# A change to a kernel

A Trainium2 kernel in raw Bass. Each change is traced through the code before it is run; then its result is given, and at the end why.

## The inputs

From the reference program:

~~~python
D_MODEL = 1024
BATCH = 1
SEQ = 256
DEPTH = 2
NORM_EPS = 1e-6
GLA_HEADS = 4
GLA_DV = D_MODEL // 8
GLA_DK = GLA_DV // 2
GLA_LOWRANK = 16
GLA_TAU = 16.0
GLA_CHUNK = 64
NSA_HEADS = 8
NSA_KV_GROUPS = 2
NSA_HEAD_DIM = D_MODEL // 16
CMP_BLOCK = 32
CMP_STRIDE = 16
CMP_HIDDEN = 4 * NSA_HEAD_DIM
SEL_BLOCK = 64
N_SELECT = 8
WINDOW = 512
Q_BLOCK = 128
D_INNER = 2 * D_MODEL
SSM_HEAD_DIM = 64
SSM_HEADS = D_INNER // SSM_HEAD_DIM
SSM_GROUPS = 4
SSM_STATE = 128
CONV_K = 4
SSM_CHUNK = 64
CONV_CH = D_INNER + 2 * SSM_GROUPS * SSM_STATE
FFN_DENSE = ((8 * D_MODEL // 3 + 127) // 128) * 128
N_EXPERTS = 8
TOP_K = 2
FFN_EXPERT = 7 * D_MODEL // 2
N_EVEN = (DEPTH + 1) // 2
N_ODD = DEPTH // 2
HYB_SPLITS = (GLA_HEADS * GLA_DK, GLA_HEADS * GLA_DK, GLA_HEADS * GLA_DV, GLA_LOWRANK, GLA_HEADS * GLA_DV,
              NSA_HEADS * NSA_HEAD_DIM, 6 * NSA_KV_GROUPS * NSA_HEAD_DIM, 3 * NSA_HEADS)
HYB_IN = sum(HYB_SPLITS)
SSM_SPLITS = (D_INNER, CONV_CH, SSM_HEADS)
def setup_inputs(seed=0):
    out = dict(first_inputs(seed))
    for name, value in second_inputs(seed + 1).items():
        if name != "x":
            out[name + "_2"] = value
    return out
def setup_inputs(seed=0):
    import zlib
    import numpy as np
    out = dict(_drawn_inputs(seed))
    spreads = {}
    factors = {'gla_gk_bias': 5.545,
     'nsa_cmp_pe': 5.256,
     'dense_mod_b': 2.887,
     'ssm_conv_b': 4.995,
     'ssm_d': 3.194,
     'moe_mod_b': 2.681,
     'gdn_norm_g_2': 8.0,
     'ffn_conv_b_2': 8.0}
    for name, (base, spread) in spreads.items():
        noise = np.random.default_rng([zlib.crc32(name.encode()), seed]).standard_normal(out[name].shape)
        drawn = base * np.exp(spread * noise) if base else spread * noise
        out[name] = __import__('jax').numpy.asarray(drawn.astype(out[name].dtype))
    for name, factor in factors.items():
        out[name] = (out[name] * factor).astype(out[name].dtype)
    return out
~~~

## The kernel

This version passes the check below. Parts that the changes do not touch are left out, as marked.

~~~python
import numpy as np
import concourse.bass as bass
from concourse import mybir
from concourse.alu_op_type import AluOpType as ALU
from contextlib import ExitStack, contextmanager
F32 = mybir.dt.float32
R32 = mybir.dt.float32r
AF = mybir.ActivationFunctionType
AX = mybir.AxisListType
D = 1024
T = 256
KC = 8
# ... lines 13 to 76 left out
    def up(self, event=None):
        self.n += self.by
        if event is not None:
            self.book.value[self.name, event] = self.n
        return self.sem, self.by
    def mark(self, event):
        self.book.value[self.name, event] = self.n
    def at(self, event):
        if self.book.counting:
            return self.sem, self.book.value.get((self.name, event), 1)
        return self.sem, self.book.value[self.name, event]
    def now(self):
        return self.sem, self.n
class Done:
    def then_inc(self, *sem):
        return self
DONE = Done()
NOTHING = (None, 0)
class Engine:
    def __init__(self, e):
        self.e, self.passed = e, {}
    def wait_ge(self, sem, n):
        if n > self.passed.get(sem, 0):
            self.passed[sem] = n
            if self.e:
                self.e.wait_ge(sem, n)
    def matmul(self, o, lhsT, rhs, start=True, stop=True, skip=False):
        return self.e.matmul(o, lhsT, rhs, start=start, stop=stop, skip_group_check=skip) if self.e else DONE
    def transpose(self, o, i, ident):
        n = i.shape[0]
        return self.e.transpose(o, i, ident[0:n, 0:n]) if self.e else DONE
    def activation(self, o, i, f, **kw):
        return self.e.activation(o, i, f, **kw) if self.e else DONE
    def table(self):
        return self.e.preload_act_table_set("natural_log_exp_and_others") if self.e else DONE
    def tensor_tensor(self, o, a, b, op):
        return self.e.tensor_tensor(o, a, b, op) if self.e else DONE
    def tensor_scalar(self, o, a, s1, op0, s2=None, op1=None):
        if not self.e:
            return DONE
# ... lines 117 to 122 stand in the diff
        return self.e.tensor_reduce(o, i, AX.X, op, negate=negate) if self.e else DONE
    def reciprocal(self, o, i):
        return self.e.reciprocal(o, i) if self.e else DONE
    def scan(self, o, a, b):
        return self.e.tensor_tensor_scan(o, a, b, 0.0, ALU.mult, ALU.add) if self.e else DONE
    def bn_stats(self, o, i):
        return self.e.bn_stats(o, i) if self.e else DONE
    def bn_aggr(self, o, i):
        return self.e.bn_aggr(o, i) if self.e else DONE
    def memset(self, o, v):
        return self.e.memset(o, v) if self.e else DONE
    def dma_start(self, o, i):
        return self.e.dma_start(o, i) if self.e else DONE
    def scatter_rows(self, o, rows, i):
        return self.e.indirect_dma_start(o, bass.IndirectOffsetOnAxis(ap=rows, axis=0), i, None) if self.e else DONE
    def gather_rows(self, o, i, rows):
        return self.e.indirect_dma_start(o, None, i, bass.IndirectOffsetOnAxis(ap=rows, axis=0)) if self.e else DONE
    def sem_inc(self, sem, n):
        return self.e.sem_inc(sem, n) if self.e else DONE
# ... lines 142 to 157 left out
    def __init__(self, i, t, was, signal=None, landed=NOTHING):
        self.i, self.t, self.was, self.landing, self.landed = i, t, was, signal, landed
# ... lines 160 to 164 left out
        self.now = [None] * len(self.tensors)
        self.next = 0
    def take(self, key, i=None):
        if i is None:
            i, self.next = self.next, (self.next + 1) % len(self.tensors)
        was = self.book.left.get((self.name, self.now[i]), NOTHING)
        assert self.book.counting or self.now[i] is None or was is not NOTHING, (self.now[i], key)
        self.now[i] = key
        self.book.place[self.name, key] = i
        return Place(i, self.tensors[i], was, self.landings[i] if self.landings else None)
    def of(self, key):
        i = self.book.place.get((self.name, key), 0) if self.book.counting else self.book.place[self.name, key]
        landed = self.landings[i].at(key) if self.landings else NOTHING
        return Place(i, self.tensors[i], NOTHING, None, landed)
    def leave(self, key, signal):
        self.book.left[self.name, key] = signal.now()
# ... lines 181 to 186 left out
    def take(self, key):
        i = self.numbers[self.k % len(self.numbers)]
        self.k += 1
        return self.ring.take(key, i)
# ... lines 191 to 209 left out
    def __init__(self, key, of, ks, cs, last, home=None, apart=0):
        self.apart = apart
        self.key, self.of, self.ks, self.cs, self.last, self.home = key, of, ks, cs, last, home
# ... lines 213 to 221 left out
def row_units(key, width, c0, per, last=True):
# ... lines 223 to 235 left out
class Units:
    def __init__(self, S, name, units, size, stack=None, slots=None, buffers=None, depth=NUNIT):
# ... lines 238 to 240 left out
        self.S, self.name, self.units = S, name, list(units)
# ... lines 242 to 260 left out
    def split_hi(self, e, n):
        u, S = self.units[n], self.S
# ... lines 263 to 266 left out
        e.activation(self.view(self.hi, n), u.raw(s.t), AF.Copy).then_inc(*S.a.up((self.name, "hi", n)))
    def low_signal(self, n):
        return self.S.g if n in self.on_gpsimd else self.S.v
    def split_lo(self, e, n):
        u, S = self.units[n], self.S
# ... lines 272 to 281 left out
    def columns(self, e, n, hT, hTl, o, c0=0, w=128, ready=None, idle=0):
        hi, lo = self.parts(e, n)
        idle_products(self.S.c, e, o[:, 0:128], idle)
        for k in range(KC):
            if ready:
                e.wait_ge(*ready(k))
# ... lines 288 to 303 left out
        self.gen, self.pace, self.calls, self.count, self.done = gen(self), (1, 1), 0, 0, set()
# ... lines 305 to 319 left out
class Kit:
    def __init__(self, nc, io, cn, out):
        self.nc, self.io, self.cn, self.out = nc, io, cn, out
# ... lines 323 to 326 left out
        psum = [self.ctx.enter_context(nc.psum_tensor(f"ps{i}", [128, 512], F32)) for i in range(8)]
        self.psum = self.ring("psum", psum)
        self.banks = self.pool(range(8))
        slots = self.sb("slots", [128, NSLOT, SLOT])
        self.slot = [slots[:, i, :] for i in range(NSLOT)]
        self.slots = self.ring("slots", self.slot, "weights")
        self.K = {}
# ... lines 334 to 336 left out
    def sb(self, name, shape, stack=None, dt=F32):
        return (self.ctx if stack is None else stack).enter_context(self.nc.sbuf_tensor(name, list(shape), dt))
# ... lines 339 to 344 left out
    def put(self, at, name, shape, dt=F32):
        with self.above(at) as stack:
            return self.sb(name, shape, stack, dt)
    def event_signal(self, name, by=1):
        s = Signal(self.book, self.ctx.enter_context(self.nc.semaphore(name)), name, by)
        self.signals.append(s)
        return s
# ... lines 352 to 360 left out
        self.K[name] = self.sb("k_" + (as_ or name), [128, self.cn[name].shape[1]], stack)
# ... lines 362 to 371 left out
    def load(self, e, key, src, of, pieces=None, slots=None):
# ... lines 373 to 386 left out
def norm_scalar(c, e, S, ready):
    e.wait_ge(*c.first.g.at("eps"))
    e.table()
    for h in range(2):
        e.wait_ge(*ready[h])
        e.activation(c.xn[:, h, :], c.X[:, h, :], AF.Square, accum_out=c.ssq[:, h:h + 1]).then_inc(*S.a.up())
        e.wait_ge(*S.a.now())
        e.activation(c.rst[:, h:h + 1], c.ssq[:, h:h + 1], AF.Ln, scale=1.0 / D, bias=c.eps[:, :]).then_inc(*S.a.up())
# ... lines 395 to 402 left out
def turn_tensor(c, e, S, src, ready, idle=(0, 0)):
    e.wait_ge(*c.ident_landed.at("ident"))
    for n in range(4):
        h, k0 = n // 2, n % 2 * 4
        ps = c.banks.take((S.name, "turned", n))
# ... lines 408 to 410 left out
        e.wait_ge(*ready[n * len(ready) // 4])
# ... lines 412 to 423 left out
def modulated_vector(c, e, S, name, hT, hTl, h):
    s1, s2 = c.s12[name]
    e.wait_ge(*columns_ready(c, name))
    e.wait_ge(*S.t.at(("turned", 2 * h)))
    for j in (4 * h, 4 * h + 1):
        n, i0, k, hs, x = modulated_piece(c, j)
        ps = c.psum.of((S.name, "turned", n))
        for i in range(2):
            e.tensor_scalar(x[:, i, :], ps.t[:, (i0 + i) * 128:(i0 + i + 1) * 128], s1[:, k + i:k + i + 1], ALU.mult, s2[:, k + i:k + i + 1], ALU.add).then_inc(*S.v.up(("modulated", j)))
# ... lines 433 to 438 left out
def modulated_scalar(c, e, S, name, hT, h, own_first=False):
    s1, s2 = c.s12[name]
    e.wait_ge(*columns_ready(c, name))
    def high(j):
        n, i0, k, hs, x = modulated_piece(c, j)
        e.wait_ge(*(S.v if n % 2 == 0 else S.a).at(("modulated", j)))
        e.activation(hT[:, k:k + 2, hs], x, AF.Copy).then_inc(*S.a.up(("HT", j)))
    for j in (4 * h + 2, 4 * h + 3):
# ... lines 447 to 449 left out
        ps = c.psum.of((S.name, "turned", n))
        e.wait_ge(*S.t.at(("turned", n)))
        for i in range(2):
            e.activation(x[:, i, :], ps.t[:, (i0 + i) * 128:(i0 + i + 1) * 128], AF.Identity, scale=s1[:, k + i:k + i + 1], bias=s2[:, k + i:k + i + 1]).then_inc(*S.a.up(("modulated", j)))
# ... lines 454 to 456 left out
def turned_scalar(c, e, S, hT):
    for n in range(4):
        h, k0 = n // 2, n % 2 * 4
        ps = c.psum.of((S.name, "turned", n))
        e.wait_ge(*S.t.at(("turned", n)))
        e.activation(hT[:, k0:k0 + 4, h * 128:(h + 1) * 128], ps.t[:, :].rearrange("p (a t) -> p a t", t=128), AF.Copy).then_inc(*S.a.up(("HT", n)))
# ... lines 463 to 466 left out
        ps = c.psum.of((S.name, "turned", n))
# ... lines 468 to 470 left out
def project_tensor(c, e, S, U, hi, lo, first, tiles, ready, banks=None, begin=None, after=None):
    count = len(tiles)
    o = {}
    def one(n, h):
        u_hi, u_lo = U.parts(e, first + n)
        hs = slice(h * 128, (h + 1) * 128)
        for f, g in enumerate(tiles[n]):
# ... lines 478 to 481 left out
            e.wait_ge(*ready(g))
            for i in range(2):
                cs = slice(i * 512, (i + 1) * 512)
# ... lines 485 to 488 left out
            for i in range(2):
                cs = slice(i * 512, (i + 1) * 512)
# ... lines 491 to 516 left out
def project_quarters(c, e, S, U, hi, lo, first, tiles, ready, banks=None, begin=None, after=None, hold=2):
    count = len(tiles)
    o = {}
    def one(n, h, i):
        u_hi, u_lo = U.parts(e, first + n)
        hs, cs = slice(h * 128, (h + 1) * 128), slice(i * 512, (i + 1) * 512)
        for f, g in enumerate(tiles[n]):
            start, end = n == 0 and f == 0, n == count - 1 and g == tiles[n][-1]
            e.wait_ge(*ready(g))
# ... lines 526 to 561 left out
def gated_vector(c, e, S, U, name, then):
    g = c.gates[GATE_SLOT[name]]
    c.side_v.until((name, "rows"))
    e.wait_ge(*c.side.v.at(("gate", name)))
    e.wait_ge(*S.t.at(("turned", 3)))
    for h in range(2):
        for i in range(2):
            cs = slice(i * 512, (i + 1) * 512)
# ... lines 570 to 573 left out
            e.tensor_tensor(c.xn[:, h, cs], ps.t[:, :], g[:, cs], ALU.mult).then_inc(*S.v.up())
            c.psum.leave((S.name, U.name, "sum", h, i), S.v)
            e.wait_ge(*S.v.now())
            e.tensor_tensor(c.X[:, h, cs], c.X[:, h, cs], c.xn[:, h, cs], ALU.add).then_inc(*S.v.up(("X", h)))
    S.v.mark("gated")
def first(c):
    io, K, X, xn = c.io, c.K, c.X, c.xn
    S = c.first = Stage(c, "first")
    for n in ("causal", "tie", "iota", "before", "ident"):
        c.const(n)
    ones = c.ones = c.sb("ones", [128, 128])
# ... lines 585 to 598 left out
    parts["ln"] = [(f"ln{i}_{n}{l}", r128(io[f"ln{i}_{n}_2"][l])) for l in range(2) for i in (1, 2) for n in ("g", "b")]
    vec = c.vec = {}
    cols, count = {}, {}
    for block, ps in parts.items():
        count[block] = sum(s.shape[0] for _, s in ps)
        cols[block] = c.sb("v_" + block, [128, count[block]])
        at = 0
        for name, s in ps:
            vec[name] = cols[block][:, at:at + s.shape[0]]
            at += s.shape[0]
    now, later = ("c", "a", "m"), ("b", "g0", "f0", "h0", "g1", "f1", "h1", "ln")
    sc, sc_e = c.sb("sc", [128, KC]), c.sb("sc_e", [128, KC])
    c.ssq, c.rst, c.eps = c.sb("ssq", [128, 2]), c.sb("rst", [128, 2]), c.sb("eps", [128, 1])
    gates = c.gates = [c.put(4 * i, f"gate{i}", [128, D]) for i in range(3)]
    s12 = c.s12 = {}
    for i, n in enumerate(("hyb", "dense", "ssm", "moe")):
        s12[n] = [c.put(12 + i / 16 + j / 32, f"s{j + 1}_{n}", [128, KC]) for j in range(2)]
# ... lines 616 to 636 stand in the diff
        c.load(e, ("hyb_mod", 0), src(0, 0, 4), (4, D))
        c.load(e, ("hyb_mod", 1), src(0, 4, 4), (4, D))
        e.dma_start(X[:, :, :], io["x"][0].rearrange("(h p) d -> p h d", p=128)).then_inc(*x_landed.up("x"))
        c.load(e, ("hyb_mod", 2), src(1, 0, 4), (4, D))
        for (k, n), sig in zip(LATE, p3_landed):
            e.dma_start(p3[:, k:k + n, :], src(1, 4 + k, n)).then_inc(*sig.up("p3"))
        for n in ("causal", "tie", "iota", "before"):
            e.dma_start(K[n][:, :], c.cn[n]).then_inc(*const_landed.up("consts"))
    def rows_of(e, b):
        at = 0
        for _, s in parts[b]:
            e.dma_start(rows[b][at:at + s.shape[0], :], s).then_inc(*rows_landed[b].up("rows"))
            at += s.shape[0]
    def scalar(e):
        rows_of(e, "c")
# ... lines 652 to 658 stand in the diff
        n = count[b]
        e.wait_ge(*ps.was)
        e.wait_ge(*ident_landed.at("ident"))
        e.wait_ge(*rows_landed[b].at("rows"))
        e.transpose(ps.t[:, 0:n], rows[b][0:n, :], K["ident"]).then_inc(*S.t.up(("cols", b)))
    def turned(e, b):
        ps = c.psum.of(("cols", b))
# ... lines 666 to 698 stand in the diff
        e.tensor_scalar(sc_e[:, :], sc_e[:, :], 1.0, ALU.add).then_inc(*S.v.up())
        e.wait_ge(*S.v.now())
# ... lines 701 to 715 stand in the diff
                    x = p3[:, k - 4, :]
                else:
                    piece = ("hyb_mod", 2 * part + k // 4)
# ... lines 719 to 739 stand in the diff
    def jobs():
        for name, slot, third, which in SIDE:
# ... lines 742 to 748 stand in the diff
                free[2] = c.hyb.v.at("gated")
# ... lines 750 to 756 stand in the diff
            yield
            for n, (part, k) in enumerate(chunks):
                if n + 2 < len(chunks):
                    get(n + 2)
                yield
# ... lines 762 to 810 stand in the diff
            yield
            yield
            for n, (part, k) in enumerate(chunks):
# ... lines 814 to 832 stand in the diff
    c.side_gpsimd, c.side_vector, c.side_tensor = side_gpsimd, side_vector, side_tensor
    S.sync, S.tensor, S.vector, S.scalar, S.gpsimd = sync, tensor, vector, scalar, gpsimd
    return S
def hybrid(c):
    io, K, X, xn, vec, ones = c.io, c.K, c.X, c.xn, c.vec, c.ones
    F = c.first
    S = c.hyb = Stage(c, "hyb")
    v, a, t, g = S.v, S.a, S.t, S.g
    W = io["hyb_w_in"][0]
# ... lines 842 to 895 left out
    Sc = c.sb("cs", [128, 2, 8, 16], pg)
# ... lines 897 to 923 left out
    def gpsimd(e):
# ... lines 925 to 928 left out
        e.dma_start(onr[:, :], io["gla_out_norm"][0].partition_broadcast(128)).then_inc(*gla_landed.up("consts"))
# ... lines 930 to 940 left out
    def tile_tensor(e, n):
# ... lines 942 to 956 left out
        ps = bk1.take(("hyb_tile", n))
# ... lines 958 to 960 left out
        if C <= n < KV0:
# ... lines 962 to 965 left out
            e.transpose(ps.t[0:64, 0:32], pe_sb[:, j, :], K["ident"]).then_inc(*t.up(("pe", j)))
    def tile_scalar(e, n):
# ... lines 968 to 977 left out
        ps = c.psum.of(("hyb_tile", n))
        x = ps.t[:, 0:256]
        if QK <= n < QK + 2:
            e.wait_ge(*t.at(("tile", n)))
            e.activation(q2[:, n - QK, :], x, AF.Copy, scale=0.125).then_inc(*a.up(("q2", n - QK)))
        elif Q <= n < C:
            e.wait_ge(*t.at(("tile", n)))
            e.activation(qT[:, n - Q, :], x, AF.Copy, scale=0.125).then_inc(*a.up(("qT", n - Q)))
        elif n in (KV0, KV1):
            j = 0 if n == KV0 else 1
            e.wait_ge(*t.at(("tile", n)))
            e.activation(kb[j][:, :], x, AF.Copy).then_inc(*a.up(("kb", j)))
        elif n in (KV0 + 1, KV1 + 1):
# ... lines 991 to 994 left out
            e.activation(vT[j][:, :], x, AF.Copy).then_inc(*a.up(("vT", j)))
# ... lines 996 to 1003 left out
        ps = None if R <= n < QK or V <= n < Q else c.psum.of(("hyb_tile", n))
# ... lines 1005 to 1085 left out
    def gla_scalar(e, n):
        if n == Z:
            e.table()
        elif n == GATES:
# ... lines 1090 to 1094 left out
            e.activation(za[:, :, :], za[:, :, :], AF.Ln, bias=1.0).then_inc(*a.up("softplus"))
# ... lines 1096 to 1100 left out
        elif GATES + 2 <= n < GATES + 4:
            for f in (n - GATES - 2,):
                for i in range(4):
                    e.activation(Ee[:, f, i * 64:(i + 1) * 64], cum[:, f, i * 64:(i + 1) * 64], AF.Exp, scale=-1.0 / 16, bias=be[:, f, i:i + 1]).then_inc(*a.up("Ee"))
    def norm_heads_scalar(e):
        sq, og8 = AT[:, :, :, :].rearrange("p g a v -> p (g a) v"), Og[:, :, :, :].rearrange("p h a v -> p (h a) v")
        e.wait_ge(*v.at(("Og", 1, 1)))
        for i in range(8):
            e.activation(sq[:, i, :], og8[:, i, :], AF.Square, accum_out=vs[:, i:i + 1]).then_inc(*a.up())
        e.wait_ge(*a.now())
        e.activation(vs[:, :], vs[:, :], AF.Ln, scale=1.0 / 128, bias=c.eps[:, :]).then_inc(*a.up())
        e.wait_ge(*a.now())
        e.activation(vs[:, :], vs[:, :], AF.Exp, scale=-0.5).then_inc(*a.up("gla_rst"))
    def scale_heads_scalar(e):
        og8 = Og[:, :, :, :].rearrange("p h a v -> p (h a) v")
        e.wait_ge(*a.at("gla_rst"))
        for i in range(8):
            e.activation(og8[:, i, :], og8[:, i, :], AF.Copy, scale=vs[:, i:i + 1]).then_inc(*a.up("Ogn"))
# ... lines 1119 to 1122 left out
    def gla_vector(e, n):
        if n == Z:
# ... lines 1125 to 1127 left out
            for f in range(2):
                e.tensor_scalar(zb[:, f, :], ps.t[:, f * 256:(f + 1) * 256], vec["gk_bias"][:, f:f + 1], ALU.add).then_inc(*v.up("zb"))
# ... lines 1130 to 1182 left out
        ps = bk1.take(("hyb_vb", j))
# ... lines 1184 to 1189 left out
        ps = c.psum.of(("hyb_vb", j))
# ... lines 1191 to 1194 left out
        ps = bk1.take("hyb_gt")
# ... lines 1196 to 1201 left out
        ps = c.psum.of("hyb_gt")
# ... lines 1203 to 1219 left out
        ps = bk2.take(("nsa_hx", j))
# ... lines 1221 to 1227 left out
    def hidden_scalar(e, j):
        ps = c.psum.of(("nsa_hx", j))
        e.wait_ge(*t.at(("hx", j)))
        e.wait_ge(*v.at("zb"))
        e.activation(hx[:, j, :], ps.t[0:30, 0:256], AF.Copy).then_inc(*a.up(("hx", j)))
        c.psum.leave(("nsa_hx", j), a)
    def turn_hidden_tensor(e):
        ps = bk2.take("nsa_hid")
# ... lines 1236 to 1242 left out
        ps = c.psum.of("nsa_hid")
# ... lines 1244 to 1270 left out
        ps = bk2.take("nsa_kcT")
# ... lines 1272 to 1278 left out
        ps = bk2.take("nsa_vct")
# ... lines 1280 to 1285 left out
        ps = c.psum.of("nsa_kcT")
# ... lines 1287 to 1289 left out
        ps = c.psum.of("nsa_vct")
# ... lines 1291 to 1294 left out
        ps = [bk2.take(("nsa_Sc", gi)) for gi in range(2)]
# ... lines 1296 to 1339 left out
        ps = bk2.take("nsa_pc")
# ... lines 1341 to 1345 left out
    def turn_compressed_scalar(e):
        ps = c.psum.of("nsa_pc")
        e.wait_ge(*t.at("pc"))
        for hf in range(2):
            e.activation(PTc[hf][:, :], ps.t[:, hf * 128:(hf + 1) * 128], AF.Copy).then_inc(*a.up(("PTc", hf)))
# ... lines 1351 to 1406 left out
        ps = bkb[br].take(("nsa_p", br, hf, hd))
# ... lines 1408 to 1415 left out
        ps = c.psum.of(("nsa_p", br, hf, hd))
# ... lines 1417 to 1422 left out
        ps = bkb[br].take(("nsa_o", br, hf))
# ... lines 1424 to 1440 left out
        ps = c.psum.of(("nsa_o", br, hf))
# ... lines 1442 to 1594 left out
        c.side_banks = bs
# ... lines 1596 to 1603 left out
        project_quarters(c, e, S, O, mh, ml, 0, [[k] for k in range(8)], lambda k: v.at(("ml", k)), [[5, 6], [7, 2]], None, out_after)
        c.side_banks = c.banks
# ... lines 1606 to 1670 left out
    S.sync, S.tensor, S.vector, S.scalar, S.gpsimd = sync, tensor, vector, scalar, gpsimd
# ... lines 1672 to 1693 left out
def dense(c):
    io, X, xn = c.io, c.X, c.xn
    before = c.hyb
    S = c.dense = Stage(c, "dense")
# ... lines 1698 to 1800 left out
    S.early_vector, S.units, S.down = early_vector, U, NU
    S.sync, S.tensor, S.vector, S.scalar, S.gpsimd = sync, tensor, vector, scalar, gpsimd
    return S
def mamba(c):
    io, K, X, xn, vec, ones, gates = c.io, c.K, c.X, c.xn, c.vec, c.ones, c.gates
    before = c.dense
    S = c.mamba = Stage(c, "ssm")
    v, a, t, g = S.v, S.a, S.t, S.g
    W = io["ssm_w_in"][0]
# ... lines 1810 to 1923 left out
        ps = bx.take(("ssm", n))
# ... lines 1925 to 1943 left out
        ps = c.psum.of(("ssm", n))
# ... lines 1945 to 1957 left out
        ps = c.psum.of(("ssm", n))
# ... lines 1959 to 2049 left out
            e.tensor_copy(cmc[:, :, :].rearrange("p a b -> p (a b)"), ps.t[:, 64:128]).then_inc(*v.up("cols"))
# ... lines 2051 to 2118 left out
        project_tensor(c, e, S, U, yh, yl, OUT, [[k] for k in range(16)], lambda k: v.at(("yl", k // 4)), [[0, 1], [2, 3]],
                       None, lambda e, n: parts(part_tensor, e, OUT + n))
# ... lines 2121 to 2165 left out
    S.early_vector, S.units = early_vector, U
    S.sync, S.tensor, S.vector, S.scalar, S.gpsimd = sync, tensor, vector, scalar, gpsimd
    return S
def experts(c):
    io, K, X, xn, ones, gates = c.io, c.K, c.X, c.xn, c.ones, c.gates
    before = c.mamba
# ... lines 2172 to 2186 left out
    to, fro = c.sb("eto", [128, 4], ph, mybir.dt.int32), c.sb("efro", [128, 4], ph, mybir.dt.int32)
# ... lines 2188 to 2201 left out
    s1, s2 = c.s12["moe"]
# ... lines 2203 to 2221 left out
    def at(n):
        return n // PER, n % PER
# ... lines 2224 to 2237 left out
        return S is again or x in (0, NE - 1)
# ... lines 2239 to 2298 left out
        ps = ubanks.take((S.name, "hT", x, j))
# ... lines 2300 to 2305 left out
        ps = c.psum.of((S.name, "hT", x, j))
# ... lines 2307 to 2313 left out
        ps = c.psum.of((S.name, "hT", x, j))
# ... lines 2315 to 2317 left out
    def put_tensor(e, S, x):
        for hf in range(2):
            for i in range(2):
# ... lines 2321 to 2324 left out
                cs = slice(i * 512, (i + 1) * 512)
# ... lines 2326 to 2342 left out
    def use_tensor(e, S, W, n):
# ... lines 2344 to 2364 left out
        for f in range(2):
            r = 2 * d + f
            e.wait_ge(*S.v.at(("hTl", x, r // 4)))
            for i in range(2):
                cs = slice(i * 512, (i + 1) * 512)
# ... lines 2370 to 2373 left out
            for i in range(2):
                cs = slice(i * 512, (i + 1) * 512)
# ... lines 2376 to 2401 left out
    def rounded_sum_scalar(e, S, x):
        for i in range(2):
            cs = slice(i * 512, (i + 1) * 512)
            e.wait_ge(*S.v.at(("Y", x, i)))
            e.activation(Yh[:, cs], Y[:, cs], AF.Copy).then_inc(*S.a.up(("Yh", x, i)))
    def low_sum_vector(e, S, x):
        for i in range(2):
            cs = slice(i * 512, (i + 1) * 512)
# ... lines 2410 to 2488 left out
        ps = c.banks.take("moe_logits")
# ... lines 2490 to 2497 left out
        ps = c.banks.take("moe_pos")
# ... lines 2499 to 2513 left out
        ps = c.psum.of("moe_logits")
# ... lines 2515 to 2536 left out
        ps = c.psum.of("moe_pos")
# ... lines 2538 to 2560 left out
        e.tensor_copy(to[:, :], rowf[:, :]).then_inc(*v.up("to"))
# ... lines 2562 to 2571 left out
        e.tensor_tensor(gt[:, :, :], gt[:, :, :], bc(e1_[:, :], 2, 8), ALU.mult).then_inc(*v.up("gate"))
# ... lines 2573 to 2685 left out
def layer(c, l):
    io, K, X, xn, ones, vec = c.io, c.K, c.X, c.xn, c.ones, c.vec
    before = c.again if l == 0 else c.layer0
    S, F = Stage(c, f"layer{l}"), Stage(c, f"layer{l}_ffn")
# ... lines 2690 to 2700 left out
    def at(kb, name, shape, dt=F32):
        return c.put(B + kb, f"{name}{l}", shape, dt)
# ... lines 2703 to 2816 left out
    columns_landed, tables_landed, rows_landed, S.rows2_landed = [c.event_signal(f"{n}{l}_landed", 16) for n in ("columns", "tables", "norm1_rows", "norm2_rows")]
# ... lines 2818 to 2912 left out
        ps = c.psum.of(key(what, r))
# ... lines 2914 to 2923 left out
        ps = pool.take(key(what))
# ... lines 2925 to 2929 left out
        ps = bsolve.take(key(what))
# ... lines 2931 to 3011 left out
            four_tensor(e, bsolve, "s1", lambda k: kd[:, k, :], lambda k: UU[:, 0, k, :])
# ... lines 3013 to 3056 left out
    def part_scalar(e, what, *i):
# ... lines 3058 to 3111 left out
        if what == "p" and i[1] % 4:
# ... lines 3113 to 3117 left out
            e.activation(PT[:, hd:hd + 2, 0:hf + 1, :], ps.t[:, 0:256 * (hf + 1)].rearrange("p (a k q) -> p a k q", a=2, q=128), AF.Copy).then_inc(*a.up(("PT", hf)))
# ... lines 3119 to 3137 left out
        ps = c.psum.of(key(what))
# ... lines 3139 to 3141 left out
    def part_vector(e, what, *i):
# ... lines 3143 to 3166 left out
            e.tensor_copy(col[:, :, :].rearrange("p h c -> p (h c)"), ps.t[:, 0:128]).then_inc(*v.up("cols"))
# ... lines 3168 to 3236 left out
        if what == "px":
            for h in range(2):
                hs = slice(h * 4, h * 4 + 4)
                name, x, done = ("XP", Xi, "X0") if i < 6 else ("PX", Xt, "Xt")
                ps = c.psum.of(key((name, i, h)))
                e.wait_ge(*(v.at((done, i - 1, h)) if i < 6 else a.at((done, i - 1, h))))
                e.wait_ge(*t.at((name, i, h)))
                e.tensor_tensor(flat(x[:, hs, :]), flat(x[:, hs, :]), ps.t[:, :], ALU.subtract).then_inc(*v.up((done, i, h)))
# ... lines 3245 to 3267 left out
        if what == "normed":
            hs = slice(4 * i, 4 * i + 4)
            e.wait_ge(*(v.at("og") if i else a.at("o0")))
            e.wait_ge(*t.at("o1" if i else "s1"))
# ... lines 3272 to 3352 left out
    def mix_scalar(e, ks):
        for k in ks:
            ps = c.psum.of(key("mT", k))
            e.wait_ge(*t.at(("mT", k)))
            e.activation(mh[:, k, :], ps.t[:, 0:256], AF.Copy).then_inc(*a.up(("mh", k)))
# ... lines 3358 to 3363 left out
    def post_scalar(e, which):
        e.table()
        for h in range(2):
            e.wait_ge(*v.at((which, "mv", h)))
            e.activation(rs_[:, h:h + 1], mv[:, h, 1:2], AF.Ln, bias=ln_eps[:, :]).then_inc(*a.up())
            e.wait_ge(*a.now())
            e.activation(rs_[:, h:h + 1], rs_[:, h:h + 1], AF.Exp, scale=-0.5).then_inc(*a.up((which, "rst", h)))
    def quarter_vector(e, units, h, i):
        cs = slice(i * 512, (i + 1) * 512)
        ps = c.psum.of(key(units.name, "sum", h, i))
        e.wait_ge(*t.at((units.name, "sum", h, i)))
        e.scalar_tensor_tensor(xn[:, h, cs], X[:, h, cs], ALPHA, ps.t[:, :], ALU.mult, ALU.add).then_inc(*v.up())
        c.psum.leave(key(units.name, "sum", h, i), v)
        e.wait_ge(*v.now())
        e.bn_stats(st[:, h, i, :], xn[:, h, cs]).then_inc(*v.up())
# ... lines 3379 to 3404 left out
    def post_vector(e, which, units, landed, h):
        for i in range(2):
            cs = slice(i * 512, (i + 1) * 512)
            ps = c.psum.of(key(units.name, "sum", h, i))
            e.wait_ge(*t.at((units.name, "sum", h, i)))
            e.scalar_tensor_tensor(xn[:, h, cs], X[:, h, cs], ALPHA, ps.t[:, :], ALU.mult, ALU.add).then_inc(*v.up())
            c.psum.leave(key(units.name, "sum", h, i), v)
            e.wait_ge(*v.now())
            e.bn_stats(st[:, h, i, :], xn[:, h, cs]).then_inc(*v.up())
# ... lines 3414 to 3417 left out
        for i in range(2):
            cs = slice(i * 512, (i + 1) * 512)
            e.scalar_tensor_tensor(xn[:, h, cs], xn[:, h, cs], mv[:, h, 0:1], lnr[:, 0, cs], ALU.subtract, ALU.mult).then_inc(*v.up())
            e.wait_ge(*v.now())
            e.wait_ge(*a.at((which, "rst", h)))
            e.scalar_tensor_tensor(X[:, h, cs], xn[:, h, cs], rs_[:, h:h + 1], lnr[:, 1, cs], ALU.mult, ALU.add).then_inc(*v.up((which, h, i)))
        v.mark((which, h))
    def hidden_split_scalar(e, i):
        e.wait_ge(*g.at(("h", i)))
        e.activation(fTh[:, i, :], cg[i % 3][:, :], AF.Copy).then_inc(*a.up(("fTh", i)))
# ... lines 3428 to 3435 left out
    def tensor(e):
# ... lines 3437 to 3444 left out
        for n in range(NF):
            for f in range(2):
                ps = c.banks.take(key("ffn", n, f))
                e.wait_ge(*ps.was)
                FU.columns(e, n, hF, hFl, ps.t[:, 0:256], f * 128, ready=lambda k: F.v.at(("HT", 4 + k // 2)), idle=0 if n or f else 6).then_inc(*t.up(("ffn_tile", n, f)))
# ... lines 3450 to 3480 left out
    def scalar(e):
# ... lines 3482 to 3507 left out
        for n in range(FFN_EARLY, len(FU) + AHEAD):
# ... lines 3509 to 3511 left out
            if 0 <= m < NF and m % 2:
                for f in range(2):
                    i = m - 1 + f
                    for what, x, k, r in (("cg", cg, m - 1, i), ("cu", cu, m, 22 + i)):
# ... lines 3516 to 3519 left out
                        e.activation(x[i % 3][:, :], ps.t[:, 0:256], AF.Identity, scale=w2_[:, r:r + 1], bias=wb[:, r:r + 1]).then_inc(*a.up((what, i)))
# ... lines 3521 to 3592 left out
def program(nc, io, cn, out):
# ... lines 3594 to 3596 left out
    last = stages[-1].result
    def sync(e):
        for s in stages:
            s.sync(e)
        for h in range(2):
            e.wait_ge(*last.v.at((last.x_event, h)))
# ... lines 3603 to 3634 left out
        def _(e):
            scalar(Engine(e))
        @block.gpsimd
        def _(e):
            gpsimd(Engine(e))
NAMES = ['x', 'c', 'hyb_norm', 'hyb_mod_w', 'hyb_mod_b', 'hyb_w_in', 'gla_gk_up', 'gla_gk_bias', 'gla_out_norm', 'nsa_cmp_pe',
         'nsa_cmp_w1', 'nsa_cmp_w2', 'hyb_w_out', 'dense_norm', 'dense_mod_w', 'dense_mod_b', 'dense_w_gu', 'dense_w_down',
         'ssm_norm', 'ssm_mod_w', 'ssm_mod_b', 'ssm_w_in', 'ssm_conv_w', 'ssm_conv_b', 'ssm_dt_bias', 'ssm_a_log', 'ssm_d',
         'ssm_gate_norm', 'ssm_w_out', 'moe_norm', 'moe_mod_w', 'moe_mod_b', 'moe_router', 'moe_w_gu', 'moe_w_down', 'final_norm',
# ... lines 3644 to 3650 stand in the diff
    return np.ascontiguousarray(a)
def kernel(**inputs):
    import concourse.bacc as bacc
    from concourse.bass_utils import run_bass_kernel_spmd
    nc = bacc.Bacc("TRN2", target_bir_lowering=False, num_devices=1)
    arrays, io, cn = {}, {}, {}
    for n in NAMES:
        a = laid_out(n, np.asarray(inputs[n]))
        arrays["in_" + n] = a
        io[n] = nc.dram_tensor("in_" + n, a.shape, mybir.dt.float32, kind="ExternalInput").ap()
# ... lines 3661 to 3663 left out
    out = nc.dram_tensor("out", (1, T, D), mybir.dt.float32, kind="ExternalOutput").ap()
# ... lines 3665 to 3667 left out
~~~

## The check

Each version is built for the chip and then run in the instruction-level simulator with its race detector on. The run must end, and the outputs must be finite and agree with the reference within bounds. A version can fail by a data race, a semaphore race, a deadlock, NaN or inf, wrong values, a read of memory that it has not written, or a refusal by the build. The simulator fills memory that was never written with NaN and refuses most reads of bytes that still belong to an earlier tile.

## Change 1, to the kernel above

~~~diff
--- before.py
+++ after.py
@@ -117,6 +117,8 @@
         return self.e.tensor_scalar(o, a, s1, None, op0) if op1 is None else self.e.tensor_scalar(o, a, s1, s2, op0, op1)
     def scalar_tensor_tensor(self, o, a, s, b, op0, op1):
         return self.e.scalar_tensor_tensor(o, a, s, b, op0, op1) if self.e else DONE
+    def product_sum(self, o, a, b, total):
+        return self.e.scalar_tensor_tensor(o, a, 1.0, b, ALU.mult, ALU.mult, accum_out=total) if self.e else DONE
     def tensor_copy(self, o, i):
         return self.e.tensor_copy(o, i) if self.e else DONE
     def tensor_reduce(self, o, i, op, negate=False):
@@ -616,21 +618,20 @@
     for l in range(2):
         for i in (1, 2):
             s12[f"ln{i}{l}"] = [vec[f"ln{i}_{n}{l}"] for n in ("g", "b")]
-    macc = c.put(12.5, "macc", [128, D])
+    scrow = c.put(12.5, "scrow", [128, D])
+    gcol = c.sb("gcol", [128, KC])
     beside = c.put(16.5, "beside", [128, 2, D])
     p3 = c.put(66.5, "p3", [128, 4, D])
     rows = {b: beside[:, 0, i * 128:(i + 1) * 128] for i, b in enumerate(now)}
     rows.update({b: gates[0][:, i * 128:(i + 1) * 128] for i, b in enumerate(later)})
-    accs = [gates[1], gates[2]]
     ident_landed, x_landed = c.event_signal("ident_landed", 16), c.event_signal("x_landed", 16)
     const_landed, p3_landed = c.event_signal("const_landed", 16), [c.event_signal(f"p3{i}_landed", 16) for i in range(3)]
     rows_landed = {b: c.event_signal(f"rows_{b}_landed", 16) for b in parts}
     c.ident_landed, c.x_landed, c.const_landed = ident_landed, x_landed, const_landed
     side = c.side = Stage(c, "side")
     beside_landed = [c.event_signal(f"beside{i}_landed", 16) for i in range(3)]
-    bias_landed = {n: c.event_signal(f"gate_{n}_landed", 16) for n in s12}
     W = io["hyb_mod_w"][0]
-    src = lambda part, k, n: W[k * 128:(k + n) * 128, part * D:(part + 1) * D].rearrange("(a p) n -> p a n", p=128)
+    src = lambda part, k, n: W[part, k * 128:(k + n) * 128, :].rearrange("(a p) n -> p a n", p=128)
     LATE = ((0, 2), (2, 1), (3, 1))
     def sync(e):
         e.dma_start(K["ident"][:, :], c.cn["ident"]).then_inc(*ident_landed.up("ident"))
@@ -652,7 +653,13 @@
         e.table()
         e.wait_ge(*S.v.at(("cols", "c")))
         e.activation(sc_e[:, :], vec["c"], AF.Exp, scale=-1.0).then_inc(*S.a.up("exp"))
-        for b in now[1:] + later:
+        rows_of(e, "a")
+        for i in range(2):
+            ps = c.psum.of(("scrow", i))
+            e.wait_ge(*S.t.at(("scrow", i)))
+            e.activation(scrow[:, i * 512:(i + 1) * 512], ps.t[:, :], AF.Copy).then_inc(*S.a.up("scrow"))
+            c.psum.leave(("scrow", i), S.a)
+        for b in now[2:] + later:
             rows_of(e, b)
     def turn(e, b, pool):
         ps = pool.take(("cols", b))
@@ -666,33 +673,31 @@
         e.wait_ge(*S.t.at(("cols", b)))
         e.tensor_copy(cols[b][:, :], ps.t[:, 0:count[b]]).then_inc(*S.v.up(("cols", b)))
         c.psum.leave(("cols", b), S.v)
-    def column_sums(e, sig, acc, ready, name, part, pool, ready4=NOTHING):
-        ps = pool.take(("mod", name, part))
-        e.wait_ge(*ps.was)
-        e.wait_ge(*S.g.at("ones"))
-        e.wait_ge(*ready)
-        for i in range(8):
-            if i == 4:
-                e.wait_ge(*ready4)
-            m = e.matmul(ps.t[:, i:i + 1], acc[:, i * 128:(i + 1) * 128], ones[:, 0:1])
-        m.then_inc(*sig.up(("mod", name, part)))
-    def column_done(e, tsig, vsig, name, part):
+    def spread(e, sig, name, ready, cols, pool):
+        for i in range(2):
+            ps = pool.take((*name, i))
+            e.wait_ge(*ps.was)
+            e.wait_ge(*ident_landed.at("ident"))
+            e.wait_ge(*ready)
+            for b in range(4):
+                k = 4 * i + b
+                m = e.matmul(ps.t[:, b * 128:(b + 1) * 128], cols[:, k:k + 1].to_broadcast([128, 128]), K["ident"][:, :])
+            m.then_inc(*sig.up((*name, i)))
+    def column_done(e, sig, name, part):
         s1, s2 = s12[name]
-        ps = c.psum.of(("mod", name, part))
-        e.wait_ge(*tsig.at(("mod", name, part)))
+        s_ = s1 if part else s2
+        e.wait_ge(*sig.now())
         e.wait_ge(*S.v.at(("cols", "m")))
-        s_ = s1 if part else s2
-        e.tensor_tensor(s_[:, :], ps.t[:, 0:8], vec[name + "_mod_b"][:, part * 8:part * 8 + 8], ALU.add).then_inc(*vsig.up(("mod", name, part)))
-        c.psum.leave(("mod", name, part), vsig)
+        e.tensor_tensor(s_[:, :], s_[:, :], vec[name + "_mod_b"][:, part * 8:part * 8 + 8], ALU.add).then_inc(*sig.up(("mod", name, part)))
         if part:
-            e.wait_ge(*vsig.now())
-            e.scalar_tensor_tensor(s1[:, :], s1[:, :], 1.0, vec[name + "_norm"], ALU.add, ALU.mult).then_inc(*vsig.up(("mod", name, "cols")))
+            e.wait_ge(*sig.now())
+            e.scalar_tensor_tensor(s1[:, :], s1[:, :], 1.0, vec[name + "_norm"], ALU.add, ALU.mult).then_inc(*sig.up(("mod", name, "cols")))
     def tensor(e):
-        for b in now:
+        turn(e, "c", c.banks)
+        spread(e, S.t, ("scrow",), S.v.at("sc"), sc, c.banks)
+        for b in now[1:]:
             turn(e, b, c.banks)
-        column_sums(e, S.t, accs[0], S.v.at(("acc", 0)), "hyb", 0, c.banks)
         turn_tensor(c, e, c.hyb, xn, [c.hyb.v.at(("xn", h)) for h in range(2)], (10, 0))
-        column_sums(e, S.t, accs[1], S.v.at(("acc", 1, 0)), "hyb", 1, c.banks, S.v.at(("acc", 1)))
     def vector(e):
         turned(e, "c")
         e.wait_ge(*S.a.at("exp"))
@@ -701,15 +706,14 @@
         e.reciprocal(sc_e[:, :], sc_e[:, :]).then_inc(*S.v.up())
         e.wait_ge(*S.v.now())
         e.tensor_tensor(sc[:, :], sc_e[:, :], vec["c"], ALU.mult).then_inc(*S.v.up("sc"))
-        e.wait_ge(*S.v.now())
+        e.wait_ge(*S.a.at("scrow"))
         for part in range(2):
-            held = NOTHING
             for k in range(8):
                 if part and k >= 4:
                     if k == 4:
                         for b in now[1:]:
                             turned(e, b)
-                        column_done(e, S.t, S.v, "hyb", 0)
+                        column_done(e, S.v, "hyb", 0)
                         for h in range(2):
                             norm_vector(c, e, c.hyb, h)
                     e.wait_ge(*p3_landed[max(0, k - 5)].at("p3"))
@@ -719,21 +723,11 @@
                     s = c.slots.of(piece)
                     e.wait_ge(*s.landed)
                     x = s.t[:, k % 4 * D:(k % 4 + 1) * D]
-                acc = accs[part][:, :]
-                e.wait_ge(*held)
-                if k == 0:
-                    e.tensor_scalar(acc, x, sc[:, 0:1], ALU.mult).then_inc(*S.v.up(("acc", part)))
-                elif part and k == 7:
-                    for i in range(2):
-                        cs = slice(i * 512, (i + 1) * 512)
-                        e.scalar_tensor_tensor(acc[:, cs], x[:, cs], sc[:, k:k + 1], acc[:, cs], ALU.mult, ALU.add).then_inc(*S.v.up(("acc", 1) if i else ("acc", 1, 0)))
-                else:
-                    e.scalar_tensor_tensor(acc, x, sc[:, k:k + 1], acc, ALU.mult, ALU.add).then_inc(*S.v.up(("acc", part)))
-                held = S.v.now()
+                e.product_sum(x, x, scrow[:, :], s12["hyb"][1 - part][:, k:k + 1]).then_inc(*S.v.up())
                 if k % 4 == 3 and not (part and k == 7):
                     c.slots.leave(piece, S.v)
         S.v.mark("early")
-        column_done(e, S.t, S.v, "hyb", 1)
+        column_done(e, S.v, "hyb", 1)
     def gpsimd(e):
         e.memset(ones[:, :], 1.0).then_inc(*S.g.up("ones"))
         e.memset(c.eps[:, :], EPS).then_inc(*S.g.up("eps"))
@@ -742,7 +736,7 @@
             chunks = [(p, k) for p in which for k in range(KC)]
             yield name, slot, [beside[:, 0, :], beside[:, 1, :], gates[third][:, :]], chunks
     def side_gpsimd(e, me):
-        free = [S.t.at(("cols", now[-1])), NOTHING, S.t.at(("mod", "hyb", 1))]
+        free = [S.t.at(("cols", now[-1])), NOTHING, NOTHING]
         for name, slot, bufs, chunks in jobs():
             w = io[name + "_mod_w"][0]
             if name == "moe":
@@ -750,7 +744,7 @@
             def get(n):
                 part, k = chunks[n]
                 e.wait_ge(*free[n % 3])
-                e.dma_start(bufs[n % 3], w[k * 128:(k + 1) * 128, part * D:(part + 1) * D]).then_inc(*beside_landed[n % 3].up((name, n)))
+                e.dma_start(bufs[n % 3], w[part, k * 128:(k + 1) * 128, :]).then_inc(*beside_landed[n % 3].up((name, n)))
             get(0)
             yield
             get(1)
@@ -762,49 +756,40 @@
                 free[n % 3] = side.v.at((name, n))
                 if k == KC - 1:
                     if part == 2:
-                        e.wait_ge(*free[2])
-                        if name == "hyb":
-                            e.wait_ge(*S.t.at(("cols", later[-1])))
-                        if name == "dense":
-                            e.wait_ge(*S.t.at(("mod", "hyb", 0)))
-                        e.dma_start(gates[slot][:, :], io[name + "_mod_b"][0, 2 * D:3 * D].partition_broadcast(128)).then_inc(*bias_landed[name].up("bias"))
                         yield
-                    yield
-                    yield
+                        yield
                     me.done.add((name, "rows" if part == 2 else ("cols", part)))
     def side_vector(e, me):
-        last = NOTHING
+        spread_before = NOTHING
         for name, slot, bufs, chunks in jobs():
+            s1, s2 = s12[name]
             yield
             yield
             for n, (part, k) in enumerate(chunks):
                 yield
+                e.wait_ge(*S.a.at("scrow"))
                 e.wait_ge(*beside_landed[n % 3].at((name, n)))
-                if k == 0:
-                    e.wait_ge(*last)
-                    e.tensor_scalar(macc[:, :], bufs[n % 3], sc[:, 0:1], ALU.mult).then_inc(*side.v.up((name, n)))
-                else:
-                    e.wait_ge(*side.v.at((name, n - 1)))
-                    e.scalar_tensor_tensor(macc[:, :], bufs[n % 3], sc[:, k:k + 1], macc[:, :], ALU.mult, ALU.add).then_inc(*side.v.up((name, n)))
+                if part == 2:
+                    e.wait_ge(*spread_before)
+                e.product_sum(bufs[n % 3], bufs[n % 3], scrow[:, :], (s2, s1, gcol)[part][:, k:k + 1]).then_inc(*side.v.up((name, n)))
                 if k < KC - 1:
                     continue
-                if part == 2:
-                    yield
+                if part < 2:
+                    column_done(e, side.v, name, part)
+                    me.done.add((name, ("cols", part)))
+                    continue
+                e.wait_ge(*side.v.now())
+                e.tensor_tensor(gcol[:, :], gcol[:, :], vec[name + "_mod_b"][:, 16:24], ALU.add).then_inc(*side.v.up(("gcol", name)))
                 yield
                 yield
-                if part < 2:
-                    column_done(e, side.t, side.v, name, part)
-                    last = side.t.at(("mod", name, part))
-                    me.done.add((name, ("cols", part)))
-                    continue
+                if name == "hyb":
+                    e.wait_ge(*S.t.at(("cols", later[-1])))
                 for i in range(2):
                     ps = c.psum.of(("gate", name, i))
-                    g = gates[slot][:, i * 512:(i + 1) * 512]
                     e.wait_ge(*side.t.at(("gate", name, i)))
-                    e.wait_ge(*bias_landed[name].at("bias"))
-                    e.tensor_tensor(g, g, ps.t[:, :], ALU.add).then_inc(*side.v.up(("gate", name)))
+                    e.tensor_copy(gates[slot][:, i * 512:(i + 1) * 512], ps.t[:, :]).then_inc(*side.v.up(("gate", name)))
                     c.psum.leave(("gate", name, i), side.v)
-                last = side.t.at(("gate", name, 1))
+                spread_before = side.t.at(("gate", name, 1))
                 me.done.add((name, "rows"))
     def side_tensor(e, me):
         for name, slot, bufs, chunks in jobs():
@@ -814,19 +799,12 @@
                 yield
                 if k < KC - 1:
                     continue
-                if part == 2:
-                    yield
+                if part < 2:
+                    me.done.add((name, ("cols", part)))
+                    continue
                 yield
                 yield
-                if part < 2:
-                    column_sums(e, side.t, macc, side.v.at((name, n)), name, part, c.side_banks)
-                    me.done.add((name, ("cols", part)))
-                    continue
-                for i in range(2):
-                    ps = c.side_banks.take(("gate", name, i))
-                    e.wait_ge(*ps.was)
-                    e.wait_ge(*side.v.at((name, n)))
-                    e.matmul(ps.t[:, :], ones[:, :], macc[:, i * 512:(i + 1) * 512]).then_inc(*side.t.up(("gate", name, i)))
+                spread(e, side.t, ("gate", name), side.v.at(("gcol", name)), gcol, c.side_banks)
                 me.done.add((name, "rows"))
     c.vectors_tensor = lambda e, i, pool: turn(e, later[i], pool)
     c.vectors_vector = lambda e, i: turned(e, later[i])
@@ -3644,7 +3622,9 @@
          'w_in_2', 'gdn_conv_w_2', 'gdn_a_log_2', 'gdn_dt_bias_2', 'gdn_norm_g_2', 'w_out_2', 'ln1_g_2', 'ln1_b_2', 'w_up_2',
          'ffn_conv_w_2', 'ffn_conv_b_2', 'w_down_2', 'ln2_g_2', 'ln2_b_2']
 def laid_out(name, a):
-    if name == "moe_w_gu":
+    if name in ("hyb_mod_w", "dense_mod_w", "ssm_mod_w", "moe_mod_w"):
+        a = a.reshape(1, D, 3, D).transpose(0, 2, 3, 1)
+    elif name == "moe_w_gu":
         a = a.reshape(NE, KC, 128, 14, 512).transpose(0, 3, 2, 1, 4).reshape(1, NE, 14, 128, KC * 512)
     elif name == "moe_w_down":
         a = a.reshape(NE, 7, 4, 128, D).transpose(0, 1, 3, 2, 4).reshape(1, NE, 7, 128, 4 * D)
~~~

### Trace

1. Hunks in order.
   - Engine gains `product_sum`: `scalar_tensor_tensor` with scalar 1.0, two mults and `accum_out=total`.
   - `macc` (12.5, 4 KiB) becomes `scrow`, same place and size. `gcol` [128, 8] is new (32 bytes). `accs` and `bias_landed` go. `src` indexes `W[part, rows, :]`.
   - `scalar`: rows "a", then copies of two PSUM tiles `("scrow", i)` to `scrow`, then rows "m" and `later`.
   - `column_sums` becomes `spread` (two banks, four matmuls each). `column_done` works in SBUF on one signal. `tensor` order is c, spread, a, m, turns.
   - `vector`: 16 `product_sum` calls into `s12["hyb"]`.
   - `side_gpsimd`, `side_vector`, `side_tensor`: same scheme, the gate built from `gcol`; the bias DMA and several waits and yields removed.
   - `laid_out`: four modulation weights are transposed on the host.

2. Arithmetic. `a.reshape(1, D, 3, D).transpose(0, 2, 3, 1)` gives [1, part, output, input]. `W[part, k*128:(k+n)*128, :]` therefore has 128 outputs on partitions and 1024 inputs on the free axis. `product_sum(x, x, scrow, s[:, k:k+1])` should leave, on partition p, the sum over inputs of weight times `sc` for output 128k+p. That is the column layout of the old result (matmul i put output i*128+p in column i). Part 0 goes to `s12["hyb"][1]` = s2 and part 1 to s1, as `column_done` expects; the side uses `(s2, s1, gcol)[part]`. The values agree.

3. Does `spread` give the row? lhsT is column k repeated 128 times and rhs is the identity, so out[m, n] = sum over p of col[p]*ident[p, n] = col[n] on every partition. Bank i holds blocks 4i to 4i+3, at columns b*128: inputs 512i to 512i+511, matching `scrow[:, i*512:(i+1)*512]`. Each matmul uses the default start. The Trainium skill's PSUM page says that flag clears written-bits over the whole bank but not data, and nothing here accumulates across blocks, so the four disjoint blocks survive. The width is 512 fp32, one bank.

4. Operand legality. Stationary step 0 along the free axis is a plain element step; dim 0 still steps one row. All operands are fp32, as in the old matmul with `acc` and `ones`. The scalar 1.0 is already used as an immediate in `column_done`. Is `accum_out` accepted by `scalar_tensor_tensor`, and does it add? The only printed user of the argument is `activation`. The skill mentions vector ops that write out their accumulator but does not name this one. This stays an unproved point, not a fault.

5. Start-up chain. Vector: `turned("c")`, waits `exp`, makes `sc`. Tensor: turn c, then spread waits `S.v.at("sc")`. Scalar has issued exp and rows "a", then waits `S.t.at(("scrow", i))`, copies, leaves on `S.a`, and issues rows "m". Vector waits `S.a.at("scrow")`, the value after the second copy. Could tensor's `turn("m")` form a cycle? Rows "m" need only the scrow copies, which need only the spread before that turn. The graph is acyclic. Vector reaches `turned` for a and m at part 1, k = 4, and nothing on scalar before those rows waits for it.

6. Banks from `c.banks`, if the pool starts at 0: c 0, scrow 1 and 2, a 3, m 4, turned 0 to 2 in 5 to 7, turned 3 in bank 0. Bank 0's `was` is the leave after `turned("c")`, long done. Both scrow tiles have a `leave`, so the assertion in `take` holds when those banks come round.

7. Main loop by hand. Part 0, k = 0 to 3: `s.landed` is waited, x is overwritten in place, and `c.slots.leave(piece, S.v)` follows at k = 3. The write is new, since x used to be only read; the same leave covers it because it follows that instruction's `up`. Part 1, k = 3 leaves piece 2; k = 4 to 7 use p3, each guarded by `p3_landed[max(0, k - 5)]`: indices 0, 0, 1, 2, matching LATE. `held` is gone, but successive calls touch different x and different accumulator columns. `column_done` begins with `e.wait_ge(*sig.now())`, so all eight columns are complete before the add.

8. Side buffers. `free[n % 3] = side.v.at((name, n))` covers the in-place write before the next DMA. `free[0]` waits for the turn of m, which on the tensor queue follows c and a. `free[2]` starts as NOTHING: the old wait protected `gates[1]` and `gates[2]` as accumulators, which no longer exist. Could the third buffer of hyb be `gates[0]`, holding `later` rows? The SIDE lines are not printed, but the old wait on `("mod", "hyb", 1)` said nothing of those rows either, and the separate `later[-1]` wait was kept only for the gate's write.

9. `gcol`. Part 2 calls wait `spread_before` = the previous gate's second spread, so columns are not overwritten while TensorE reads them. After k = 7, `side.v.now()`, then the bias add, then `("gcol", name)`; spread waits on it. The bias reads `vec[name + "_mod_b"][:, 16:24]`, columns that no printed old line used. The parts lines are left out; 24 rows for each of four names would be 96, which suits one transpose. The order against `cols "m"` is met, since the main `column_done` waited for it on the same queue.

10. Gate write. Removed waits were `free[2]`, `later[-1]`, `("mod", "hyb", 0)` and the bias landing. The vector copy into `gates[slot]` follows `side.t` gate, which follows gcol, which follows `side.v.now()`: earlier buffer use is finished even if slot equals third. For hyb, `S.t.at(("cols", later[-1]))` moved to vector; vector formerly depended on the same turns through the bias DMA, so no new dependency arises. Old gate readers in `gated_vector` sit on the vector engine and are followed by `S.v.now()` waits. The copy fills all 1024 columns, so no unwritten byte remains.

11. Yields. For parts 0 and 1 all three generators lose two; for part 2 all three lose one. Their mutual alignment holds; work only moves earlier against the main stages. Whether the earlier `moe` wait on `c.hyb.v.at("gated")` can block GpSimd too soon depends on pacing lines not shown. Every `done` event is still added: the gpsimd one after its two yields, the column ones immediately.

12. Weighing. No fault is found on the printed lines. The riskiest new accesses are the in-place `product_sum` with its accumulator column, closed by `sig.now()`, the slot leaves and `free`, and the `16:24` slice, which rests on an unseen table. Remaining doubt is the builder's handling of `accum_out` and the shifted pacing. A pass is forecast.

Verdict before the run: it passes the check (chance of passing: 76 in 100).

### Result

The version read memory that it had not written, or went out of bounds.

~~~text
RuntimeError: Attempt to read data for sbuf tensor gcol (id: 55) accessed memory that's potentially conflicting with
  - gate0 (line 340, 
~~~

## Trying a fix

A read of `gcol` (id 55) was refused because its bytes may conflict with `gate0`; line 340 belongs to `gate0` and the message is cut there. The change adds `gcol = c.sb("gcol", [128, KC])` after `gates` has placed `gate0` through `c.put(4 * i, ...)`, so at offset 0. `put` allocates inside `with self.above(at) as stack:` and leaves that stack on return, likely handing the bytes back to the allocator. The next lasting `c.sb` then starts at the same base and lands on `gate0`, where the `later` rows and gates live. `ssq`, `rst`, `eps` and `sc` precede the first `put`. A repair can reserve the 32 bytes before that first `put`. This keeps one lasting reservation and needs no unseen gap among fixed offsets. No other printed `c.sb` in `first` follows the puts.

~~~diff
--- before.py
+++ after.py
@@ -612,4 +612,5 @@
     sc, sc_e = c.sb("sc", [128, KC]), c.sb("sc_e", [128, KC])
     c.ssq, c.rst, c.eps = c.sb("ssq", [128, 2]), c.sb("rst", [128, 2]), c.sb("eps", [128, 1])
+    gcol = c.sb("gcol", [128, KC])
     gates = c.gates = [c.put(4 * i, f"gate{i}", [128, D]) for i in range(3)]
     s12 = c.s12 = {}
@@ -620,5 +621,4 @@
             s12[f"ln{i}{l}"] = [vec[f"ln{i}_{n}{l}"] for n in ("g", "b")]
     scrow = c.put(12.5, "scrow", [128, D])
-    gcol = c.sb("gcol", [128, KC])
     beside = c.put(16.5, "beside", [128, 2, D])
     p3 = c.put(66.5, "p3", [128, 4, D])
~~~

With `gcol` reserved before `gate0`, the placed tensors should all start above it, and `gates`, `s12`, `scrow` and `beside` keep their mutual distances. The lasting reservation is still 32 bytes, which the failing version already carried through its build, so the space total should hold. What remains is a second fault behind the first: the values of `accum_out`, the shifted yields, or the third buffer's removed wait. These were not settled by the stopped run, but a pass is likelier. Chance of passing: 76 in 100.

The patched version failed with a semaphore race.

~~~text
SemaphoreRace: DVE (I-20433) waits for semaphore $130 beside2_landed >= 288, which can be met by Pool (I-29250) (incremented it to 288) and also by Pool (I-29256) (incremented it to 304): on hardware the wait may pass after either.
~~~

### A second try, on top of the first

The first fault is gone, and a second that it hid shows. If `hyb` has 8 side chunks and `dense` and `ssm` 24 each, likely from the unprinted `SIDE`, `beside2_landed` rises 2, 8 and 8 times by 16. Then 288 is `ssm` chunk 23 and 304 is `moe` chunk 2. For `moe`, `free[2] = c.hyb.v.at("gated")` replaces `side.v.at(("ssm", 23))`, so Pool issues the 304 DMA without DVE having passed its wait for 288. Nor has Pool waited for the 288 increment. The old code was covered by `e.wait_ge(*free[2])` before the bias DMA, which the change deleted along with that DMA. A repair can wait for the old `free[2]` before overwriting it. Elsewhere `free` keeps its value from job to job, so this place alone loses it.

~~~diff
--- before.py
+++ after.py
@@ -741,4 +741,5 @@
             w = io[name + "_mod_w"][0]
             if name == "moe":
+                e.wait_ge(*free[2])
                 free[2] = c.hyb.v.at("gated")
             def get(n):
~~~

Pool now passes the event of `ssm` chunk 23 before any `moe` DMA, and that event follows the DVE wait for 288, so the increment to 304 is ordered after it. The old code waited for the same event slightly earlier, before the bias DMA, so a new deadlock is unlikely. No space changes. A further lost order or wrong `accum_out` values may still lie behind this race, but the printed lines show neither. Chance of passing: 82 in 100.

The patched version passed the check.

The run confirms both repairs: the first patch cleared the overlap and exposed the race, and the added wait cleared that; the patched version was not run on a chip. The patch cures both faults. As in the kernel before the change, GpSimd issues no `moe` DMA, not even chunks 0 and 1, before `ssm` chunk 23 is used. The chunk counts were guessed from the left-out `SIDE`, and the first try also rests on the left-out body of `above`.

## Why change 1 failed

The first fault follows from `put`, which allocates inside `with self.above(at) as stack: return self.sb(...)`. The block ends on return while the tensor stays in use, so a lasting plain `sb` that comes later can receive the bytes of a tensor placed by `put`. In the first kernel every printed `c.sb` of this stage stood before the gates, and `macc` was a `put`.

The second rule is about a wait for at least a count. An increment that the wait did not count is safe when it is ordered after the wait, or after the increments that the wait counted. The buffer's `free` entry gives the first order, and an entry that is replaced before it is waited for gives neither. Before the change the wait in front of the bias DMA supplied it.

A chip would likely be harmed by the overlap (not run). Nothing printed orders the `product_sum` writes to `gcol` against the turn of the `later` rows: the `later[-1]` wait comes only before the gate copy. A stored gate could be overwritten without notice.

The trace in hindsight. Step 1 logged "`gcol` [128, 8] is new (32 bytes)" and gave `scrow` its place but `gcol` none. No step then asked where `c.sb` puts it. Step 9 checked only who reads and writes `gcol` in what order, which assumes that the bytes belong to it alone. Step 12 sent its doubt to `accum_out` and pacing. The body of `above` is left out, yet the closing of the stack in `put` is visible, and so is the place of the new line after the gates.

Steps 8 and 10 missed the second fault. Step 8 says that `free[n % 3]` covers each buffer before its next DMA, but for `moe` the assignment `free[2] = c.hyb.v.at("gated")` replaces that entry. Step 10 let the old `free[2]` wait go and looked only at the gate write. Step 11 came to the `gated` line itself, but asked only whether it could block GpSimd too soon. Step 12 nevertheless counted `free` among what closes the new accesses. The run after the first try isolated this fault, and the patched version restores the order with one wait.

Two counts that hold, though neither bears on the faults, are in step 7, the indices 0, 0, 1, 2 for `p3_landed`, and in step 11, two and one yields lost.

To carry over. When a change adds a plain stack allocation in code that also places tensors by offset in a context that closes at once, check whether the new line stands before those placements; if it stands after, work out which placed tensor's bytes it receives. When a change deletes a wait, follow the variable it waited on to its next assignment: if that replaces the value before anything else waits for it, check whether another wait still gives that order.
